# A change to a kernel

A Trainium2 kernel in raw Bass for eight cores. Each change is traced through the code before it is run; then its result is given, and at the end why.

## The inputs

From the reference program:

~~~python
D_MODEL = 1024
BATCH = 1
SEQ = 1024
DEPTH = 1
HG_HEADS = 4
HG_DK = 128
HG_DV = 128
HG_W = HG_HEADS * HG_DK
HG_VW = HG_HEADS * HG_DV
HG_CHUNK = 64
SB_HEADS = 8
SB_DH = 64
SB_W = SB_HEADS * SB_DH
DA_HEADS = 4
DA_DH = 64
DA_DV = 2 * DA_DH
DA_QK = DA_HEADS * 2 * DA_DH
DA_W = DA_HEADS * DA_DV
REL_BUCKETS = 32
REL_MAX_DIST = 128
D_FF = 2816
CONV_W = 3
Q_BLOCK = 128
N_BRANCH = 3
RMS_EPS = 1e-6
IN_SPLITS = (HG_W, HG_W, HG_VW, HG_VW,
             SB_W, SB_W, SB_W,
             DA_QK, DA_QK, DA_W,
             N_BRANCH * D_MODEL)
IN_WIDTH = sum(IN_SPLITS)
kernel_name = 'hybrid_hgrn2_stickbreak_diffattn_block'
_drawn_inputs = setup_inputs
def setup_inputs(seed: int = 0) -> dict:
    key = jax.random.key(seed)
    ks = jax.random.split(key, 18)
    def nrm(k, shape, scale):
        return jax.random.normal(k, shape, jnp.float32) * scale
    ff2 = 2 * D_FF
    return {
        'x': nrm(ks[0], (BATCH, SEQ, D_MODEL), 1.0),
        'attn_norm_w': 1.0 + nrm(ks[1], (DEPTH, D_MODEL), 0.05),
        'w_in': nrm(ks[2], (DEPTH, D_MODEL, IN_WIDTH), D_MODEL ** -0.5),
        'hgrn_lower_bounds': nrm(ks[3], (DEPTH, HG_W), 0.5),
        'hgrn_onorm_w': 1.0 + nrm(ks[4], (DEPTH, HG_DV), 0.05),
        'w_hgrn_out': nrm(ks[5], (DEPTH, HG_VW, D_MODEL), HG_VW ** -0.5),
        'w_sb_out': nrm(ks[6], (DEPTH, SB_W, D_MODEL), SB_W ** -0.5),
        'diff_lambda': nrm(ks[7], (DEPTH, 4, DA_DH), 0.1),
        'diff_onorm_w': 1.0 + nrm(ks[8], (DEPTH, DA_DV), 0.05),
        'w_diff_out': nrm(ks[9], (DEPTH, DA_W, D_MODEL), DA_W ** -0.5),
        'rel_bias': nrm(ks[10], (REL_BUCKETS, DA_HEADS), 0.5),
        'w_out': nrm(ks[11], (DEPTH, D_MODEL, D_MODEL), D_MODEL ** -0.5),
        'ffn_norm_w': 1.0 + nrm(ks[12], (DEPTH, D_MODEL), 0.05),
        'w_up': nrm(ks[13], (DEPTH, D_MODEL, ff2), D_MODEL ** -0.5),
        'conv_w': nrm(ks[14], (DEPTH, CONV_W, ff2), CONV_W ** -0.5),
        'conv_b': nrm(ks[15], (DEPTH, ff2), 0.01),
        'w_down': nrm(ks[16], (DEPTH, D_FF, D_MODEL), D_FF ** -0.5),
        'final_norm_w': 1.0 + nrm(ks[17], (D_MODEL,), 0.05),
    }
def setup_inputs(seed=0):
    import zlib
    import numpy as np
    out = dict(_drawn_inputs(seed))
    spreads = {}
    factors = {'hgrn_onorm_w': 3.697, 'conv_b': 8.0, 'diff_onorm_w': 3.813, 'ffn_norm_w': 3.15}
    for name, (base, spread) in spreads.items():
        noise = np.random.default_rng([zlib.crc32(name.encode()), seed]).standard_normal(out[name].shape)
        drawn = base * np.exp(spread * noise) if base else spread * noise
        out[name] = __import__('jax').numpy.asarray(drawn.astype(out[name].dtype))
    for name, factor in factors.items():
        out[name] = (out[name] * factor).astype(out[name].dtype)
    return out
~~~

## The kernel

This version passes the check below. Parts that the changes do not touch are left out, as marked.

~~~python
from contextlib import ExitStack
import math
import numpy as np
import concourse.bass as bass
from concourse import mybir
F32 = mybir.dt.float32
F32R = mybir.dt.float32r
I32 = mybir.dt.int32
ALU = mybir.AluOpType
ACT = mybir.ActivationFunctionType
AX = mybir.AxisListType
CORES = 8
P = 128
S = 1024
D = 1024
KT = D // P
HALF = 512
NT = S // P
HALO = 2
HALO_ROWS = 32
NQ = P + HALO
OWN = slice(HALO, NQ)
HEADS = 4
DH = 64
BT = 512 // P
LEVELS = 7
STEPS = LEVELS + 1
FT = 2816 // P
DOWN_LAG = 3
EPS = 1e-6
NEG = -1e30
CAUSAL = 3 * NEG
EXP_CAP = 40.0
QK_SCALE = DH ** -0.5
HG_SCALE = P ** -0.5
LAM_INIT = 0.8 - 0.6 * math.exp(0.0)
BUCKETS, MAX_DIST = 32, 128
# ... lines 38 to 45 left out
OWN_FIRST, OWN_BETWEEN = 4, 3
X_SLOT = (0, 1, 2, 3, 4, 2, 3, 0)
NORMS = (2, 3, 0, 4, 1, 5, 6, 7)
PAST = S - P
ASC = S + 1
DESC = 2 * P - 1
ROW = ASC + DESC
HG, SB, DA = range(3)
LEFT, RIGHT, BOTH = range(3)
W_IN = {"hq": 0, "hf": 4, "hv": 8, "hg": 12, "sq": 16, "sk": 20, "sv": 24, "dq": 28, "dk": 32, "dv": 36, "gate": 40}
SLOTS, LATE_SLOTS = 4, 3
RAW_SLOTS, W_RAW, K_RAW, V_RAW, A_RAW = 9, 8, 8, 1, 4
BANKS = 4
# ... lines 59 to 76 left out
    for kind, args in mlp_sequence():
# ... lines 78 to 80 left out
AT = {u: n for n, u in enumerate(UNITS)}
def own_after(q):
    units = [(kind, u) for kind in "QG" for u in range(4)]
    at = q - OWN_FIRST
# ... lines 85 to 97 left out
    add = lambda kind, args, unit, parts=KT: groups.append((kind, args, AT[unit], parts))
    values = lambda b, w: [add("V", (b, half, i), ("in", W_IN[w] + 2 * (half == RIGHT))) for half, i in value_order(b)]
    col = lambda w, u: ("in", W_IN[w] + u)
    for q in range(CHUNKS):
        for half in [half for half, i in value_order(HG) if i == q]:
            add("V", (HG, half, q), ("in", W_IN["hv"] + 2 * (half == RIGHT)), KT if q >= RAW_CHUNKS else 2 * KT)
        for kind, u in own_after(q):
# ... lines 105 to 133 left out
GROUPS = make_groups()
GROUP_AT = {(kind, args): g for g, (kind, args, _, _) in enumerate(GROUPS)}
def last_unit(g, part):
    kind, args, unit, parts = GROUPS[g]
    if kind == "V":
        b, half, i = args
# ... lines 140 to 142 left out
    if kind in ("F", "K"):
# ... lines 144 to 147 left out
def used_events():
    at = {AT["down", f]: ("down_ps", f + 1) for f in range(FT)}
# ... lines 150 to 153 left out
USED = used_events()
# ... lines 155 to 161 left out
LATE = SPLIT_OF[AT["down", 0]]
def before(i):
    size, first = (SLOTS, 0) if i < LATE else (LATE_SLOTS, LATE)
# ... lines 165 to 167 left out
def lo_by(i):
    return "dve" if i < SLOTS else "pool"
# ... lines 170 to 177 stand in the diff
    waiting, consumed = [], set()
    def parts_of(*names, together=1):
        out = []
        for first in range(0, len(names), together):
            block = names[first:first + together]
            counts = [1 if name[0] == "down" else GROUPS[GROUP_AT[name]][3] for name in block]
            for part, name in [(part, name) for part in range(counts[0]) for name in block]:
# ... lines 185 to 188 left out
                unit, count = (AT["down", name[1][0]], 1) if down else (GROUPS[g][2], last_unit(g, part))
# ... lines 190 to 192 left out
                at = state["split"]
# ... lines 194 to 205 left out
    def run(parts, between=()):
        between = list(between)
        for n, steps in enumerate(parts):
            while between and between[0][0] <= n:
                order.append(between.pop(0)[1])
            order.extend(steps)
        order.extend(step for _, step in between)
    def wide(steps):
        return [(at if at <= 16 else 16 + (at - 16) // 2 if at <= 112 else at - 48, step) for at, step in steps]
    values = lambda b: parts_of(*[("V", (b, half, i)) for half, i in value_order(b)])
# ... lines 216 to 223 left out
        at = lambda n, *steps: [(n, step) for step in steps]
# ... lines 225 to 265 left out
    run(values(SB), wide(
        [(3, ("hg_state", 2)), (20, ("hg_halo", 2)), (20, ("hg_turn", 3))] + levels[:1]
        + levels[1:2] + [(30, ("hg_state", 3))] + levels[2:4] + [(41, ("hg_halo", 3))] + levels[4:]))
    order.append(("sb_setup",))
# ... lines 270 to 277 stand in the diff
    da = [(4, ("da_bias",)), (5, ("da_halo", 0)), (4, ("da_halo_exp",)), (9, ("da_logits", 0, 0)), (3, ("da_halo_norm",)),
          (6, ("da_logits", 0, 1)), (4, ("da_exp", 0)), (6, ("da_halo", 1)), (10, ("da_comb", 0)), (18, ("da_turn", 0))]
# ... lines 280 to 299 left out
    run(mlp, [(len(mlp) - at, ("up_tail", 2 * FT + n)) for n, at in enumerate((3,))])
    order.append(("norm3",))
    assert not waiting
    return order
# ... lines 304 to 316 stand in the diff
    for at, step in enumerate(ORDER):
        step_at[step] = at
    group_end = {}
    for g, (_, _, unit, parts) in enumerate(GROUPS):
# ... lines 321 to 326 left out
    slot = 0
    free = []
    for count, at in ((RAW_SLOTS, lambda i: 0),
                      (W_RAW, lambda i: group_end[SPLITS[LATE - SLOTS + i // 2]]),
                      (K_RAW, lambda i: step_at["da_logits", HEADS - 1, 1]),
                      (V_RAW, lambda i: step_at["da_pv", HEADS - 1]),
                      (A_RAW, lambda i: step_at["evac", GROUP_AT["y", (DA, KT - 1)]])):
# ... lines 334 to 338 left out
        at, slot = min(free)
# ... lines 340 to 345 left out
PLACES, ISSUED_AT = make_places()
def product(eng, out, a_hi, a_lo, b_hi, b_lo, start, stop):
    eng.matmul(out, a_hi, b_hi, start=start, stop=False, skip_group_check=True)
    eng.matmul(out, a_hi, b_lo, start=False, stop=False, skip_group_check=True)
    return eng.matmul(out, a_lo, b_hi, start=False, stop=stop, skip_group_check=True)
def f32(ap):
    return ap.bitcast(F32)
def at_least(eng, sem, value):
    if value > 0:
        eng.wait_ge(sem, value)
# ... lines 356 to 359 left out
const_in rows_in sb_const_in done evacuated hi_act hi_pool lo_dve lo_pool
sq_ok sq_half sq_sum_ok xw_ok ss_ok ln_ok rstd_ok col_ps col_ln col_ok y_ok hT_hi hT_lo ones_ok own_ok own_in head_in0 head_in1 halo_in levels_in x_own_in final_in
v_hi values_out q_hi zeroed
sg_ok abs_ok exp_ok lnf_ok logf_ok tiny_ok scan_ok arg_ok hg_x krow_ps turned krow_ok
# ... lines 364 to 370 stand in the diff
c0_ok c1_ok silu_ok a_ok a_hi a_lo down_ps sq3_ok mean3_ok ln3_ok r3_ok yw3_ok y3_dve y3_act stored
"""
def program(nc, dram, out):
    with ExitStack() as outer:
# ... lines 375 to 377 left out
        bias_rows = nc.dram_tensor("bias_rows", [HEADS, ROW], F32).ap()
        def sb(ctx, name, shape, dt=F32):
            return ctx.enter_context(nc.sbuf_tensor(name, shape, dt))
# ... lines 381 to 387 left out
        ident = sb(stay, "ident", [P, P])
# ... lines 389 to 402 left out
        def filler(ctx, name, columns):
            sb(ctx, name, [P, columns])
        region_a, region_b = ExitStack(), ExitStack()
# ... lines 406 to 409 left out
        with ExitStack() as start:
# ... lines 411 to 414 left out
            hot = sb(start, "hot", [BUCKETS, ROW + HEADS])
            lam4 = sb(start, "lam4", [P, 4, DH])
        with ExitStack() as hg:
# ... lines 418 to 423 left out
            sg, later = oT[HG], oT[SB][:].rearrange("p h q -> p (h q)")
# ... lines 425 to 428 left out
            krow = sb(hg, "hg_krow", [1, P])
            levels = sb(hg, "hg_levels", [P, STEPS, P], I32)
# ... lines 431 to 447 stand in the diff
        da_q = sb(region_a, "da_q", [P, HEADS, 2, NQ], F32R)
        hq = sb(region_a, "da_hq", [P, HEADS, HALO_ROWS])
        bias = sb(region_a, "da_bias", [P, 2, S])
        bias_h = sb(region_a, "da_bias_h", [P, S])
# ... lines 452 to 461 left out
        flip = lg[:, 0, HALF:HALF + P]
        filler(region_a, "a_rest", 2 * KT * S - (2 * HEADS * NQ + HEADS * HALO_ROWS + 6 * S + NT * NQ
                                                 + NT * 8 + 3 * KT * NQ + 2 * HEADS * NQ + HEADS * P + 2 * NQ))
        filler(region_b, "v_kept", 2 * NT * 4 * P)
# ... lines 466 to 472 stand in the diff
        x2 = sb(region_b, "x2", [P, KT, NQ])
        sq2 = sb(region_b, "sq2", [P, KT, NQ])
        h2 = sb(region_b, "h2", [P, KT, NQ])
        c = sb(region_b, "c", [P, C_SLOTS, 2, P])
# ... lines 477 to 487 left out
        ps = [outer.enter_context(nc.psum_tensor(f"ps{i}", [P, 2 * HALF], F32)) for i in range(4)]
        bank = lambda b: ps[b // 2][:, (b % 2) * HALF:(b % 2 + 1) * HALF]
        T0, T1 = ps[2], ps[3]
        keys = lambda u: (k01, k23)[u // 2][:, u % 2]
        block = outer.enter_context(nc.Block())
        s = sem
        g_of = lambda kind, *args: GROUP_AT[kind, args]
# ... lines 495 to 498 left out
        xslot = lambda l: (hge[:, 0:HALF], hge[:, HALF:S], logf[:, 0:HALF])[l % 3]
        kq = logf[:, HALF:S]
# ... lines 501 to 506 stand in the diff
                if slot < count:
                    return tiles[:, slot]
                slot -= count
        def x_of(q):
            return xr[X_SLOT[q]][:]
        def x_loaded(eng, q):
            eng.wait_ge(x_in[X_SLOT[q]], 16 if q < X_SLOTS else 32)
        def raw_loaded(eng, n):
            eng.wait_ge(raw_in[n % IN_FLIGHT], 16 * (n // IN_FLIGHT + 1))
# ... lines 516 to 518 left out
        def out_wait(eng, g):
            count = sum(is_plain(n) == is_plain(g) for n in range(g + 1))
            eng.wait_ge(s["values_out" if is_plain(g) else "evacuated"], count)
        def used_wait(eng, n):
            signal, count = USED[n]
# ... lines 524 to 538 left out
        def _(sp):
# ... lines 540 to 585 left out
            for at, step in enumerate(ORDER):
# ... lines 587 to 589 left out
                elif kind == "rows":
                    sp.wait_ge(s["row_ok"], 3)
                    sp.dma_start(bias_rows, rowmask[:]).then_inc(s["rows_out"], 16)
                elif kind == "hg_gate":
                    sp.wait_ge(s["rows_out"], 16)
                    sp.wait_ge(s["hT_lo"], CHUNKS)
                    sp.dma_start(levels[:], dram["hg_levels"]).then_inc(s["levels_in"], 16)
# ... lines 597 to 609 stand in the diff
                        src = bias_rows[0, r % 2:r % 2 + PAST]
                        src = bass.AP(src.tensor, src.offset, [[ROW, HEADS], [1, PAST]])
                        sp.dma_start(bias_h[r:r + (HEADS - 1) * HALO_ROWS + 1:HALO_ROWS, P:S], src).then_inc(s["halo_in"], 16)
# ... lines 613 to 616 left out
                elif kind == "x_own":
                    sp.wait_ge(s["da_pv"], HEADS)
# ... lines 619 to 630 left out
        def _(pool):
            pool.memset(ones[:], 1.0).then_inc(s["ones_ok"], 1)
            def copy(out_ap, in_ap):
                return pool.tensor_scalar(out_ap, in_ap, 1.0, 0.0, ALU.mult, ALU.add)
# ... lines 635 to 647 left out
            for step in ORDER:
# ... lines 649 to 653 left out
                elif kind == "hg_gate":
# ... lines 655 to 659 left out
                    out_wait(pool, g_of("V", HG, RIGHT, 0))
                    copy(v_own[:], v_plain[:, 0, 0]).then_inc(s["zeroed"], 1)
                elif kind == "hg_diag":
                    pool.wait_ge(s["arg_ok"], HEADS)
# ... lines 664 to 686 stand in the diff
                    pool.memset(hq[:], 0.0)
                    pool.memset(bias_h[:, P:S], 0.0).then_inc(s["zeroed"], 1)
                    pool.memset(bias_h[:, 0:P], CAUSAL)
                elif kind == "da_bias":
                    pool.wait_ge(s["halo_in"], 16 * 5)
                    pool.tensor_tensor(bias_h[:, P:S], bias_h[:, P:S], pad[:, P:S], ALU.add).then_inc(s["pad_ok"], 1)
# ... lines 693 to 704 left out
        def _(act):
            act.preload_act_table_set(EXP_LN)
            def split_hi(n):
                if hi_by(n) == "act":
                    make_hi(act, n)
                    act.activation(ring(n, 0), raw_of(SPLITS[n]), ACT.Copy).then_inc(s["hi_act"], 1)
            def evacuate(g):
                kind, args = GROUPS[g][:2]
                ps_g = bank(g % BANKS)
                if kind == "V":
                    b, half, i = args
                    act.wait_ge(s["done"], g + 1)
# ... lines 717 to 723 stand in the diff
                        act.wait_ge(s["zeroed"], 2)
                    if b == HG and i < RAW_CHUNKS:
                        act.wait_ge(s["col_ok"], i + 1)
                        act.activation(v_plain[:, i, 0, cols], ps_g, ACT.Identity, scale=column[:, i:i + 1]).then_inc(s["values_out"], 1)
                    elif b != SB:
                        act.activation(v_plain[:, i, 0, cols], ps_g, ACT.Copy).then_inc(s["values_out"], 1)
                    else:
                        act.activation(v[:, i, 0, cols], ps_g, ACT.Copy).then_inc(s["v_hi"], 1)
# ... lines 732 to 745 stand in the diff
                    cols = slice(HALF * h, HALF * (h + 1))
                    act.wait_ge(s["done"], g + 1)
                    at_least(act, s["turned"], u)
                    act.activation(hge[:, cols], ps_g, ACT.Abs).then_inc(s["abs_ok"], 1)
                    act.wait_ge(s["abs_ok"], n + 1)
                    act.activation(hge[:, cols], hge[:, cols], ACT.Exp, scale=-1.0).then_inc(s["exp_ok"], 1)
                    act.wait_ge(s["exp_ok"], n + 1)
                    act.activation(hge[:, cols], hge[:, cols], ACT.Ln, bias=1.0).then_inc(s["lnf_ok"], 1)
                    if h == 1:
                        out_wait(act, g)
                        act.activation(f128[:, u:u + 1], logf[:, P:P + 1], ACT.Exp).then_inc(s["tiny_ok"], 1)
                        act.activation(k128[:, u:u + 1], hge[:, P:P + 1], ACT.Exp, scale=-1.0).then_inc(s["tiny_ok"], 1)
# ... lines 758 to 773 stand in the diff
                    act.wait_ge(s["zeroed"], 4)
                    act.activation(da_q[:, u, 0], ps_g[:, 0:NQ], ACT.Copy, scale=QK_SCALE)
                    for h in range(2):
                        rows = slice(DH * h, DH * (h + 1))
                        act.activation(hq[rows, u, HALO * h:HALO * (h + 1)], ps_g[rows, 0:HALO], ACT.Copy,
                                       scale=QK_SCALE).then_inc(s["q_hi"], 1)
                elif kind == "out":
                    d = args[0]
                    out_wait(act, g)
# ... lines 783 to 785 left out
            def up(n):
                if n < 2 * FT:
# ... lines 788 to 792 left out
                    act.activation(c[:, f % C_SLOTS, i], bank(g % BANKS)[:, OWN], ACT.Identity, bias=taps[:, 3:4],
                                   scale=taps[:, 2:3]).then_inc(s["c0_ok"], 1)
# ... lines 795 to 802 left out
            def finish(b, part):
# ... lines 804 to 820 left out
                for i in range(2):
                    act.activation(r[:, 2 * i:2 * i + 2], bank(4 + i)[:, 0:2 * NQ].rearrange("p (h q) -> p h q", h=2), ACT.Ln,
                                   bias=eps, scale=1.0 / P).then_inc(s["fin_ln"], 1)
# ... lines 824 to 846 stand in the diff
                        act.activation(oT[SB][rows, u], bank(7)[rows, cols], ACT.Copy).then_inc(s["so_hi"], 1)
            for step in ORDER:
                kind, args = step[0], step[1:]
                if kind == "hi":
# ... lines 851 to 977 left out
        def _(dve):
# ... lines 979 to 983 left out
            def evacuate(g):
                kind, args = GROUPS[g][:2]
                ps_g = bank(g % BANKS)
                if is_plain(g):
                    return
                if kind == "V" or kind == "K":
                    dve.wait_ge(s["v_hi"], HI_GROUPS.index(g) + 1)
                    if kind == "V":
                        b, half, i = args
                        cols = value_cols(half)
                        dst, src, ps_g = v[:, i, 1, cols], v[:, i, 0, cols], ps_g[:, 0:cols.stop - cols.start]
# ... lines 995 to 1002 stand in the diff
                elif kind == "up":
                    up(2 * args[0] + args[1])
                else:
                    dve.wait_ge(s["done"], g + 1)
                    if kind == "Q":
                        queries(g, *args)
                    elif kind == "G":
                        dve.tensor_copy(sg[:, args[1]], ps_g[:, 0:NQ]).then_inc(s["evacuated"], 1)
                    elif kind == "gate":
                        dve.tensor_copy(sig[:, args[0]], ps_g[:, 0:NQ]).then_inc(s["evacuated"], 1)
                    elif kind == "y":
                        merge(g, *args)
                    else:
# ... lines 1016 to 1019 left out
                        dve.tensor_tensor(x2[:, d], ps_g[:, 0:NQ], x_own[:, d], ALU.add).then_inc(s["evacuated"], 1)
            def queries(g, b, u):
                ps_g = bank(g % BANKS)
                if b == HG:
# ... lines 1024 to 1037 stand in the diff
            def log_gates(g, u, h):
                n = 2 * u + h
                ps_g = bank(g % BANKS)
                cols = slice(HALF * h, HALF * (h + 1))
# ... lines 1042 to 1044 left out
                dve.scalar_tensor_tensor(out=logf[:, cols], in0=ps_g, scalar=0.0, in1=hge[:, cols], op0=ALU.min,
                                         op1=ALU.subtract).then_inc(s["logf_ok"], 1)
# ... lines 1047 to 1068 left out
                dve.tensor_tensor(target, banks, sig[:, 2 * p:2 * p + 2], ALU.mult).then_inc(s["evacuated"], 2)
# ... lines 1070 to 1125 left out
            def finish(b, part):
# ... lines 1127 to 1135 left out
                if b == HG:
                    dve.wait_ge(s["sg_ok"], 1)
                    dve.tensor_tensor(r, r, sg[:], ALU.mult).then_inc(s["fin_rg"], 1)
                    dve.wait_ge(s["fin_rg"], 1)
# ... lines 1140 to 1163 stand in the diff
                dve.wait_ge(s["mx_ok"], u + 1)
                dve.tensor_scalar(nm, mx, -1.0, None, ALU.mult).then_inc(s["nm_ok"], 1)
            def difference(u):
# ... lines 1167 to 1170 left out
                dve.tensor_tensor(rl, rs[:, 1:2], neg_lam, ALU.mult).then_inc(s["comb_ok"], 1)
# ... lines 1172 to 1305 left out
        def _(pe):
            def own_product(g, n, kt, moving, first, last):
                return pe.matmul(bank(g % BANKS)[:, 0:NQ], raw_of(n)[:, kt], moving, start=first, stop=last, skip_group_check=True)
            def raw_values(g, part):
# ... lines 1310 to 1314 left out
                return pe.matmul(bank(g % BANKS)[:, cols], x_of(q)[:, k], raw_of(unit)[:, k], start=k == 0, stop=k == KT - 1,
                                 skip_group_check=True)
            def part_of(g, part):
                kind, args, n, parts = GROUPS[g]
                first, last = part == 0, part == parts - 1
                ps_g = bank(g % BANKS)
# ... lines 1321 to 1325 left out
                elif first:
                    if is_split(n):
                        split_wait_all(SPLIT_OF[n] + (0 if kind != "V" else 3 if args[1] == BOTH else 1))
                    else:
                        raw_loaded(pe, n)
                if kind == "V" and args[0] == HG and args[2] < RAW_CHUNKS:
                    pass
                elif kind == "V":
# ... lines 1334 to 1340 stand in the diff
                    mm = product(pe, ps_g[:, 0:tiles * P], hT[:, part, 0, rows], hT[:, part, 1, rows], w_hi, w_lo, first, last)
                elif kind in "FK":
                    cols = slice(HALF * args[-1], HALF * (args[-1] + 1))
                    mm = product(pe, ps_g, ring(SPLIT_OF[n], 0)[:, part], ring(SPLIT_OF[n], 1)[:, part], hT[:, part, 0, cols],
# ... lines 1345 to 1368 left out
            def down(f):
# ... lines 1370 to 1373 left out
                for half in range(2):
                    cols = slice(HALF * half, HALF * (half + 1))
                    w_hi, w_lo = (flat(ring(n, part))[:, cols] for part in range(2))
                    mm = product(pe, T1[:, cols], a_hl[:, f, 0], a_hl[:, f, 1], w_hi, w_lo, False, last)
                    if half == 1 or last:
                        mm.then_inc(s["down_ps"], 1)
            def split_wait_all(n):
# ... lines 1381 to 1432 stand in the diff
                if kind == "mm":
                    part_of(*args)
                elif kind == "down":
                    down(*args)
                elif kind == "column":
# ... lines 1438 to 1440 left out
                    for i in range(PARTIAL):
                        mm = pe.matmul(bank(6 + q)[:, 0:1], sq[:, q, i], ones[:, 0:1], start=i == 0, stop=i == PARTIAL - 1,
                                       skip_group_check=True)
# ... lines 1444 to 1575 left out
                elif kind == "da_pv":
# ... lines 1577 to 1583 left out
                    for j in range(NT):
                        mm = pe.matmul(bank(6)[:, 0:NQ], v_plain[:, j, 0, cols], wT[:, j], start=j == 0, stop=j == NT - 1,
                                       skip_group_check=True)
                    mm.then_inc(s["da_pv"], 1)
                elif kind == "norm2":
# ... lines 1589 to 1593 left out
                    for d in range(KT):
                        pe.matmul(T1[:, P * d:P * (d + 1)], x2[:, d, OWN], ident[:], start=P * d % HALF == 0, stop=False,
                                  skip_group_check=True)
def host_constants():
    i = np.arange(P)
    key, query = i[:, None], i[None, :]
# ... lines 1600 to 1611 stand in the diff
    scaled = np.log(np.maximum(n, 1).astype(np.float32) / exact) / math.log(MAX_DIST / exact)
    large = np.minimum(exact + (scaled * (BUCKETS - exact)).astype(np.int32), BUCKETS - 1)
    bucket = np.where(n < exact, n, large)
    hot = (np.arange(BUCKETS)[:, None] == bucket[None, :]).astype(np.float32)
# ... lines 1616 to 1622 left out
    pick = np.zeros((P, 2 * HEADS), np.float32)
    for u in range(HEADS):
        for h in range(2):
# ... lines 1626 to 1632 stand in the diff
    return w.reshape(r // P, P, c // P, P).transpose(2, 1, 0, 3)
# ... lines 1634 to 1656 left out
    for core in range(CORES):
        first = P * core
        earlier = x[:first][::-1]
        rows = np.concatenate([x[first:first + P], earlier, np.zeros((PAST - first, D), x.dtype)])
        own = np.concatenate([rows[P:P + HALO][::-1], rows[:P]])
# ... lines 1662 to 1667 left out
    dram = {n: nc.dram_tensor("in_" + n, v.shape, mybir.dt.from_np(v.dtype), kind="ExternalInput").ap()
            for n, v in maps[0].items()}
# ... lines 1670 to 1672 left out
    own = [r.results[core]["out0"] for core in range(CORES)]
    return np.ascontiguousarray(np.concatenate(own))[None]
~~~

## The check

Each version is built for the chip and then run in the instruction-level simulator with its race detector on. The run must end, and the outputs must be finite and agree with the reference within bounds. A version can fail by a data race, a semaphore race, a deadlock, NaN or inf, wrong values, a read of memory that it has not written, or a refusal by the build. The simulator fills memory that was never written with NaN and refuses most reads of bytes that still belong to an earlier tile. The race detector takes semaphore waits and drains, with what follows from them, as order. Queue order serves between TensorE's matmuls and transposes, except in the row-tile case below; on another engine it does not order a compute instruction's write after an earlier compute instruction's read, whatever the distance. It also counts as data races, when nothing orders them, two engines on one PSUM bank and 32-partition quadrant, reads included; two matmuls from different row tiles of one tiling mode into one bank and quadrant; and two Pool instructions in which different Q7 cores both read or both write the same 16 partitions, the cores being counted from each operand's start partition. A wait on an engine's compute instruction covers its earlier compute instructions. Most reads of SBUF or PSUM bytes last written under another tensor's name are refused, padding included.

## Change 1, to the kernel above

~~~diff
--- before.py
+++ after.py
@@ -170,8 +170,18 @@
 def count_to(by, engine, i):
     return sum(by(m) == engine for m in range(i + 1))
 def is_plain(g):
-    return GROUPS[g][0] == "V" and GROUPS[g][1][0] != SB
+    kind, args = GROUPS[g][:2]
+    return (kind == "V" and args[0] != SB) or (kind == "K" and args[0] == SB)
 HI_GROUPS = [g for g, group in enumerate(GROUPS) if group[0] in "VK" and not is_plain(g)]
+def key_rows(j):
+    if j in (0, NT - 1):
+        return slice(P * j, P * (j + 1))
+    first = P + 2 * P * ((j - 1) // 2) + (j - 1) % 2
+    return slice(first, first + 2 * P - 1, 2)
+def tiles_in(k):
+    return len(SB_BLOCKS[k % NB])
+def paired(k):
+    return sum(tiles_in(n) == 2 for n in range(k + 1))
 def make_order():
     order = []
     state = {"split": 0, "used": 0, "part": 0, "hi": 0}
@@ -270,8 +280,8 @@
     run(parts_of(("Q", (SB, 0)), ("K", (SB, 0, 0)), ("K", (SB, 0, 1))))
     for u in range(1, 4):
         run(parts_of(("K", (SB, u, 0)), ("Q", (SB, u)), ("K", (SB, u, 1))),
-            [(at, ("sb", NT * (u - 1) + j)) for j, at in enumerate((2, 5, 8, 10, 16, 18, 20, 22) if u == 1 else (2, 4, 6, 9, 15, 18, 20, 22))])
-    run(values(DA), [(7 + 4 * j, ("sb", NT * 3 + j)) for j in range(NT + SB_TAIL)])
+            [(at, ("sb", NB * (u - 1) + b)) for b, at in enumerate((2, 6, 11, 17, 21))])
+    run(values(DA), [(at, ("sb", NB * 3 + b)) for b, at in enumerate((5, 14, 23, 31, 39, 46, 52, 58, 64, 70))])
     run(parts_of(*[("K", (DA, u, h)) for u in range(4) for h in range(2)]))
     order.append(("da_load",))
     run(parts_of(*[("Q", (DA, u)) for u in range(4)]))
@@ -304,13 +314,15 @@
 HI_GAP = 3
 DA_FIRST, DA_REST = 24, 24
 LO_LAG = 8
+SB_BLOCKS = ((0,), (1, 2), (3, 4), (5, 6), (7,))
+NB = len(SB_BLOCKS)
+SB_STEPS = HEADS * NB
+MASKED = 2
 TRI, REST, W_EXP, W_LO, PV = 2, 3, 3, 4, 5
-SB_TAIL = PV
 SIG_TILES = ((0, 2 * KT), (2 * KT, 3 * KT))
 NZ, NE, NS, NW = 5, 2, 3, 3
 C_SLOTS = 4
 SILU_LAG, A_LAG, A_HI_LAG, A_LO_LAG = 1, 1, 2, 2
-MASK_COLS = 5 * P + 4 * NQ
 ORDER = make_order()
 def make_places():
     step_at = {}
@@ -364,7 +376,7 @@
 xT_ok state_ps s129_ok s128_ok halo_ps kq_ok step_ps lev_d lev_e lev_x keep_ok
 qe_e qe_ok inter_ps intra_ps o_ok
 fin_sq fin_ss fin_ln fin_r fin_rg fin_o
-mask_ok z_ok zc_ok cap_ok e_ok l_ok sp_ok sp_hi sp_lo tri_ok rest_ok sarg_ok w_ok w_hi w_lo pv_ok so_hi
+mask_ok z_ok zc_dve zc_act cap_ok e_ok l_ok sp_ok both_ok near_ok sp_hi sp_lo tri_ok rest_ok sarg_ok w_ok w_hi w_lo pv_ok so_hi
 row_ps row_ok rows_out lam_step flip_ps bias_own pad_ok lg_ps lg_ok mx_ok nm_ok p_ok comb_ok w_ready
 halo_turned halo_copied halo_put da_turned wT_act wT_dve da_pv da_o
 sig_ok m_sum sq2_ok ss2_ok ln2_ok r2_ok h2_ok
@@ -431,17 +443,19 @@
             by_head = lambda ap: ap.rearrange("p (h t) -> p h t", h=HEADS)
             score = by_head(suffix[:, 0:HALF])
             hg_o = by_head(hge[:, 0:HEADS * NQ])
-        q_bd = sb(region_b, "sb_q", [P, 2, 2, 2 * NQ], F32R)
+        q_sb = sb(region_b, "sb_q", [P, 2, NQ])
         masks = sb(region_b, "sb_masks", [P, 5, P], F32R)
-        negmask = sb(region_b, "sb_negmask", [P, 2, 2 * NQ], F32R)
+        negmask = sb(region_b, "sb_negmask", [P, 3, NQ])
+        with ExitStack() as scratch:
+            k_sb = sb(scratch, "k_sb", [P, 2, S])
+            zc = sb(scratch, "sb_zc", [P, NZ, 2, 2 * NQ])
+            e = sb(scratch, "sb_e", [P, NE, 2, 2 * NQ])
+            sp_hl = sb(scratch, "sb_sp", [P, NS, 2, 2 * NQ], F32R)
+            w_hl = sb(scratch, "sb_w", [P, NW, 2, 2, 2 * NQ], F32R)
+        with ExitStack() as scratch:
+            sb(scratch, "below_masks", [P, 2 * S])
+            mask_raw = sb(scratch, "sb_mask_raw", [P, 5, P])
         k01 = sb(region_b, "k01", [P, 2, 2, S], F32R)
-        with ExitStack() as scratch:
-            zc = sb(scratch, "sb_zc", [P, NZ, 2 * NQ])
-            e = sb(scratch, "sb_e", [P, NE, 2 * NQ])
-            sp_hl = sb(scratch, "sb_sp", [P, NS, 2, 2 * NQ], F32R)
-            w_hl = sb(scratch, "sb_w", [P, NW, 2, 2 * NQ], F32R)
-        with ExitStack() as scratch:
-            mask_raw = sb(scratch, "sb_mask_raw", [P, MASK_COLS])
         k23 = sb(region_b, "k23", [P, 2, 2, S], F32R)
         region_b.close()
         region_a.close()
@@ -466,7 +480,7 @@
         pad = sb(region_b, "da_pad", [P, S])
         m = sb(region_b, "m", [P, KT, NQ])
         region_b.close()
-        filler(region_b, "below_k", 2 * NT * 4 * P + 2 * 2 * 2 * NQ + 5 * P + 2 * 2 * NQ)
+        filler(region_b, "below_k", 2 * NT * 4 * P + S + KT * NQ)
         raw_k = sb(region_b, "raw_k", [P, K_RAW, KT, P])
         region_b.close()
         x_own = sb(region_b, "x_own", [P, KT, NQ])
@@ -501,6 +515,20 @@
         flat = lambda ap: ap.rearrange("p c t -> p (c t)")
         def ring(i, part):
             return W[:, i % SLOTS, part] if i < LATE else W_late[:, (i - LATE) % LATE_SLOTS, part]
+        def last_use(eng, k):
+            if k % NB < NB - 1:
+                eng.wait_ge(s["rest_ok"], sum(n % NB < NB - 1 for n in range(k + 1)))
+            else:
+                eng.wait_ge(s["tri_ok"], k + 1)
+        def of_tiles(ap, k):
+            return ap[:, 0:tiles_in(k)]
+        def logits(k):
+            n = tiles_in(k)
+            return T0.rearrange("p (h n) -> p h n", h=2)[:, :, 0:n * NQ].rearrange("p h (t q) -> p t h q", t=n)
+        def logits_wait(eng, k):
+            masked = k % NB < MASKED
+            count = sum((n % NB < MASKED) == masked for n in range(k + 1))
+            eng.wait_ge(s["zc_dve" if masked else "zc_act"], count)
         def raw_of(n):
             slot = PLACES[n]
             for tiles, count in ((raw, RAW_SLOTS), (raw_w, W_RAW), (raw_k, K_RAW), (raw_v, V_RAW), (raw_a, A_RAW)):
@@ -597,13 +625,14 @@
                 elif kind == "sb_setup":
                     sp.wait_ge(s["fin_o"], 1)
                     sp.dma_start(mask_raw[:], dram["sb_masks"]).then_inc(s["sb_const_in"], 16)
+                    sp.dma_start(negmask[:], dram["sb_neg"]).then_inc(s["sb_const_in"], 16)
                 elif kind == "da_load":
                     sp.wait_ge(s["done"], past_k)
                     src = bias_rows[0, ASC:ASC + P]
                     src = bass.AP(src.tensor, src.offset, [[1, P], [ROW, HEADS], [1, P]])
                     sp.dma_start(hankel, src).then_inc(s["own_in"], 16)
                     sp.dma_start(flip, dram["flip"]).then_inc(s["own_in"], 16)
-                    sp.wait_ge(s["pv_ok"], HEADS * NT)
+                    sp.wait_ge(s["pv_ok"], SB_STEPS)
                     sp.dma_start(pad[:], dram["pad"]).then_inc(s["halo_in"], 16)
                     sp.wait_ge(s["zeroed"], 4)
                     for r in range(4):
@@ -664,23 +693,26 @@
                     pool.memset(suffix[:, 0:HALF], 0.0).then_inc(s["zeroed"], 1)
                 elif kind == "sb_setup":
                     pool.wait_ge(s["fin_o"], 1)
-                    pool.memset(f32(q_bd[:]), 0.0)
-                    pool.wait_ge(s["sb_const_in"], 16)
-                    copy(masks[:], mask_raw[:, 0:5 * P].rearrange("p (n t) -> p n t", n=5))
-                    copy(negmask[:], mask_raw[:, 5 * P:MASK_COLS].rearrange("p (n t) -> p n t", n=2)).then_inc(s["mask_ok"], 1)
+                    pool.wait_ge(s["sb_const_in"], 32)
+                    copy(masks[:], mask_raw[:]).then_inc(s["mask_ok"], 1)
                 elif kind == "sb":
                     k = args[0]
                     i = k - W_EXP
-                    if 0 <= i < HEADS * NT:
+                    if 0 <= i < SB_STEPS:
                         pool.wait_ge(s["w_ok"], i + 1)
                         at_least(pool, s["pv_ok"], i - NW + 1)
-                        copy(w_hl[:, i % NW, 0], zc[:, i % NZ]).then_inc(s["w_hi"], 1)
-                    if k < HEADS * NT:
+                        copy(of_tiles(w_hl[:, i % NW, 0], i), of_tiles(zc[:, i % NZ], i)).then_inc(s["w_hi"], 1)
+                    if k < SB_STEPS:
                         pool.wait_ge(s["sp_ok"], k + 1)
-                        at_least(pool, s["rest_ok"], k - NS + 1)
-                        copy(sp_hl[:, k % NS, 0], e[:, k % NE]).then_inc(s["sp_hi"], 1)
+                        total = e[:, k % NE, tiles_in(k) - 1]
+                        if tiles_in(k) == 2:
+                            pool.tensor_tensor(total, total, e[:, k % NE, 0], ALU.add).then_inc(s["both_ok"], 1)
+                            pool.wait_ge(s["both_ok"], paired(k))
+                        if k >= NS:
+                            last_use(pool, k - NS)
+                        copy(sp_hl[:, k % NS, 0], total).then_inc(s["sp_hi"], 1)
                         pool.wait_ge(s["sp_hi"], k + 1)
-                        pool.tensor_tensor(sp_hl[:, k % NS, 1], e[:, k % NE], f32(sp_hl[:, k % NS, 0]),
+                        pool.tensor_tensor(sp_hl[:, k % NS, 1], total, f32(sp_hl[:, k % NS, 0]),
                                            ALU.subtract).then_inc(s["sp_lo"], 1)
                 elif kind == "da_load":
                     pool.wait_ge(s["done"], past_k)
@@ -717,7 +749,7 @@
                     if b == SB and (half, i) in ((LEFT, 0), (BOTH, 2)):
                         act.wait_ge(s["state_ps"], 2 if half == LEFT else HEADS)
                     if b == DA and i == 0:
-                        act.wait_ge(s["pv_ok"], 2 * NT if half == LEFT else HEADS * NT)
+                        act.wait_ge(s["pv_ok"], 2 * NB if half == LEFT else SB_STEPS)
                     cols = value_cols(half)
                     ps_g = ps_g[:, 0:cols.stop - cols.start]
                     if b == SB and i == 0 and half == LEFT:
@@ -732,14 +764,14 @@
                 elif kind == "K":
                     b, u, h = args
                     act.wait_ge(s["done"], g + 1)
+                    cols = slice(HALF * h, HALF * (h + 1))
                     if b == SB:
                         act.wait_ge(s["fin_o"], 1)
-                        at_least(act, s["z_ok"], NT * (u - 1))
+                        at_least(act, s["z_ok"], NB * (u - 1))
+                        act.activation(k_sb[:, u % 2, cols], ps_g, ACT.Copy).then_inc(s["values_out"], 1)
                     else:
-                        act.wait_ge(s["pv_ok"], HEADS * NT)
-                    cols = slice(HALF * h, HALF * (h + 1))
-                    slot = k01[:, u % 2] if b == SB else keys(u)
-                    act.activation(slot[:, 0, cols], ps_g, ACT.Copy).then_inc(s["v_hi"], 1)
+                        act.wait_ge(s["pv_ok"], SB_STEPS)
+                        act.activation(keys(u)[:, 0, cols], ps_g, ACT.Copy).then_inc(s["v_hi"], 1)
                 elif kind == "F":
                     u, h = args
                     n = 2 * u + h
@@ -758,16 +790,6 @@
                         act.wait_ge(s["arg_ok"], u + 1)
                         act.activation(key4[:, u], hge[:, 0:P], ACT.Exp)
                         act.activation(hge[:, P:S], hge[:, P:S], ACT.Exp).then_inc(s["hg_x"], 1)
-                elif kind == "Q" and args[0] == SB:
-                    u = args[1]
-                    act.wait_ge(s["done"], g + 1)
-                    if u == 0:
-                        act.wait_ge(s["mask_ok"], 1)
-                    at_least(act, s["z_ok"], NT * (u - 1))
-                    for h in range(2):
-                        rows, cols = slice(DH * h, DH * (h + 1)), slice(NQ * h, NQ * (h + 1))
-                        act.activation(q_bd[rows, u % 2, 0, cols], ps_g[rows, 0:NQ], ACT.Copy,
-                                       scale=QK_SCALE).then_inc(s["q_hi"], 1)
                 elif kind == "Q" and args[0] == DA:
                     u = args[1]
                     act.wait_ge(s["done"], g + 1)
@@ -824,23 +846,25 @@
                 act.wait_ge(s["fin_ln"], 2 * n)
                 act.activation(r, r, ACT.Exp, scale=-0.5).then_inc(s["fin_r"], 1)
             def stick(k):
-                K = HEADS * NT
-                if k < K:
+                if k < SB_STEPS and k % NB >= MASKED:
                     act.wait_ge(s["z_ok"], k + 1)
                     at_least(act, s["w_lo"], k - NZ + 1)
-                    act.activation(zc[:, k % NZ], bank(4 + k % 2)[:, 0:2 * NQ], ACT.Copy).then_inc(s["zc_ok"], 1)
+                    out = of_tiles(zc[:, k % NZ], k).rearrange("p t (h q) -> p t h q", h=2)
+                    act.activation(out, logits(k), ACT.Copy).then_inc(s["zc_act"], 1)
                 i = k - W_EXP
-                if 0 <= i < K:
+                if 0 <= i < SB_STEPS:
                     act.wait_ge(s["sarg_ok"], i + 1)
-                    act.activation(zc[:, i % NZ], zc[:, i % NZ], ACT.Exp).then_inc(s["w_ok"], 1)
-                if k < K:
+                    w = of_tiles(zc[:, i % NZ], i)
+                    act.activation(w, w, ACT.Exp).then_inc(s["w_ok"], 1)
+                if k < SB_STEPS:
                     act.wait_ge(s["cap_ok"], k + 1)
-                    act.activation(e[:, k % NE], e[:, k % NE], ACT.Exp).then_inc(s["e_ok"], 1)
+                    e_k = of_tiles(e[:, k % NE], k)
+                    act.activation(e_k, e_k, ACT.Exp).then_inc(s["e_ok"], 1)
                     act.wait_ge(s["e_ok"], k + 1)
-                    act.activation(e[:, k % NE], e[:, k % NE], ACT.Ln, bias=1.0).then_inc(s["l_ok"], 1)
+                    act.activation(e_k, e_k, ACT.Ln, bias=1.0).then_inc(s["l_ok"], 1)
                 i = k - PV
-                if i >= 0 and i % NT == NT - 1:
-                    u = i // NT
+                if i >= 0 and i % NB == NB - 1:
+                    u = i // NB
                     act.wait_ge(s["pv_ok"], i + 1)
                     for h in range(2):
                         rows, cols = slice(DH * h, DH * (h + 1)), slice(NQ * h, NQ * (h + 1))
@@ -995,8 +1019,7 @@
                     else:
                         b, u, h = args
                         cols = slice(HALF * h, HALF * (h + 1))
-                        slot = k01[:, u % 2] if b == SB else keys(u)
-                        dst, src = slot[:, 1, cols], slot[:, 0, cols]
+                        dst, src = keys(u)[:, 1, cols], keys(u)[:, 0, cols]
                     dve.tensor_tensor(dst, ps_g, f32(src), ALU.subtract).then_inc(s["evacuated"], 1)
                 elif kind == "F":
                     log_gates(g, *args)
@@ -1024,14 +1047,11 @@
                     dve.tensor_scalar(q4[:, u], ps_g[:, OWN], HG_SCALE, None, ALU.mult)
                     dve.tensor_scalar(q_halo[:, u], ps_g[:, 0:HALO], HG_SCALE, None, ALU.mult).then_inc(s["evacuated"], 1)
                 elif b == SB:
+                    dve.wait_ge(s["fin_o"], 1)
+                    at_least(dve, s["z_ok"], NB * (u - 1))
+                    dve.tensor_scalar(q_sb[:, u % 2], ps_g[:, 0:NQ], QK_SCALE, None, ALU.mult).then_inc(s["evacuated"], 1)
+                else:
                     dve.wait_ge(s["q_hi"], 2 * u + 2)
-                    for h in range(2):
-                        rows, cols = slice(DH * h, DH * (h + 1)), slice(NQ * h, NQ * (h + 1))
-                        lo = dve.scalar_tensor_tensor(out=q_bd[rows, u % 2, 1, cols], in0=ps_g[rows, 0:NQ], scalar=QK_SCALE,
-                                                      in1=f32(q_bd[rows, u % 2, 0, cols]), op0=ALU.mult, op1=ALU.subtract)
-                    lo.then_inc(s["evacuated"], 1)
-                else:
-                    dve.wait_ge(s["q_hi"], 8 + 2 * u + 2)
                     lo = dve.scalar_tensor_tensor(out=da_q[:, u, 1], in0=ps_g[:, 0:NQ], scalar=QK_SCALE, in1=f32(da_q[:, u, 0]),
                                                   op0=ALU.mult, op1=ALU.subtract)
                     lo.then_inc(s["evacuated"], 1)
@@ -1140,24 +1160,38 @@
                 onorm = hg_onorm if b == HG else da_onorm
                 dve.scalar_tensor_tensor(out=oT[b][:], in0=o, scalar=onorm, in1=r, op0=ALU.mult, op1=ALU.mult).then_inc(s["fin_o"], 1)
             def stick(k):
-                K = HEADS * NT
-                if k < K:
-                    dve.wait_ge(s["zc_ok"], k + 1)
+                if k < SB_STEPS:
+                    z, e_k = of_tiles(zc[:, k % NZ], k), of_tiles(e[:, k % NE], k)
+                    if k % NB < MASKED:
+                        dve.wait_ge(s["z_ok"], k + 1)
+                        dve.wait_ge(s["sb_const_in"], 32)
+                        at_least(dve, s["w_lo"], k - NZ + 1)
+                        n = tiles_in(k)
+                        mask = negmask[:, k % NB:k % NB + n].rearrange("p t (o q) -> p t o q", o=1).to_broadcast([P, n, 2, NQ])
+                        dve.tensor_tensor(z.rearrange("p t (h q) -> p t h q", h=2), logits(k), mask, ALU.add).then_inc(s["zc_dve"], 1)
+                    logits_wait(dve, k)
                     at_least(dve, s["sp_lo"], k - NE + 1)
-                    dve.tensor_scalar(e[:, k % NE], zc[:, k % NZ], EXP_CAP, None, ALU.min).then_inc(s["cap_ok"], 1)
+                    at_least(dve, s["near_ok"], paired(k - NE))
+                    dve.tensor_scalar(e_k, z, EXP_CAP, None, ALU.min).then_inc(s["cap_ok"], 1)
+                i = k - TRI + 1
+                if 0 <= i < SB_STEPS and tiles_in(i) == 2:
+                    dve.wait_ge(s["both_ok"], paired(i))
+                    dve.tensor_tensor(zc[:, i % NZ], zc[:, i % NZ], e[:, i % NE], ALU.subtract).then_inc(s["near_ok"], 1)
                 i = k - TRI
-                if 0 <= i < K:
+                if 0 <= i < SB_STEPS:
                     dve.wait_ge(s["tri_ok"], i + 1)
-                    dve.tensor_tensor(zc[:, i % NZ], zc[:, i % NZ], bank(6)[:, 0:2 * NQ],
-                                      ALU.subtract).then_inc(s["sarg_ok"], 1)
+                    at_least(dve, s["near_ok"], paired(i))
+                    z_i = of_tiles(zc[:, i % NZ], i)
+                    later = bank(6)[:, 0:2 * NQ].rearrange("p (o n) -> p o n", o=1).to_broadcast([P, tiles_in(i), 2 * NQ])
+                    dve.tensor_tensor(z_i, z_i, later, ALU.subtract).then_inc(s["sarg_ok"], 1)
                 i = k - W_LO
-                if 0 <= i < K:
+                if 0 <= i < SB_STEPS:
                     dve.wait_ge(s["w_hi"], i + 1)
-                    dve.tensor_tensor(w_hl[:, i % NW, 1], zc[:, i % NZ], f32(w_hl[:, i % NW, 0]),
-                                      ALU.subtract).then_inc(s["w_lo"], 1)
-                if k < K:
+                    hi, lo = (of_tiles(w_hl[:, i % NW, part], i) for part in range(2))
+                    dve.tensor_tensor(lo, of_tiles(zc[:, i % NZ], i), f32(hi), ALU.subtract).then_inc(s["w_lo"], 1)
+                if k < SB_STEPS:
                     dve.wait_ge(s["l_ok"], k + 1)
-                    dve.tensor_tensor(e[:, k % NE], e[:, k % NE], zc[:, k % NZ], ALU.max).then_inc(s["sp_ok"], 1)
+                    dve.tensor_tensor(e_k, e_k, z, ALU.max).then_inc(s["sp_ok"], 1)
             def negate_max(u):
                 dve.wait_ge(s["lg_ok"], 1 + 4 * u + 4)
                 dve.tensor_tensor(mx, half_mx[:, 0], half_mx[:, 1], ALU.max).then_inc(s["mx_ok"], 1)
@@ -1334,7 +1368,7 @@
                     b, half, i = args
                     if b == HG and first:
                         pe.wait_ge(s["hT_lo"], normed(i))
-                    rows = slice(P * i, P * (i + 1))
+                    rows = key_rows(i) if b == SB else slice(P * i, P * (i + 1))
                     slot = SPLIT_OF[n] % SLOTS
                     tiles = 4 if half == BOTH else 2
                     w_hi, w_lo = (W[:, slot:slot + tiles, w, part] for w in range(2))
@@ -1381,52 +1415,55 @@
                 for k in ({n, n - 1} if n else {n}):
                     split_wait(pe, k)
             def stick(k):
-                K = HEADS * NT
-                if k < K:
-                    u, j = divmod(k, NT)
-                    if j == 0:
+                if k < SB_STEPS:
+                    u, b = divmod(k, NB)
+                    if b == 0:
                         out_wait(pe, g_of("Q", SB, u))
+                        out_wait(pe, g_of("K", SB, u, 0))
+                    if b == NB // 2:
+                        out_wait(pe, g_of("K", SB, u, 1))
+                    if k == 0:
+                        pe.wait_ge(s["fin_ln"], 2)
                         pe.wait_ge(s["mask_ok"], 1)
-                        out_wait(pe, g_of("K", SB, u, 0))
-                    if j == NT // 2:
-                        out_wait(pe, g_of("K", SB, u, 1))
-                    at_least(pe, s["zc_ok"], k - 1)
-                    if k < 2:
-                        pe.wait_ge(s["fin_ln"], 2)
-                    z, k_u, tile = bank(4 + k % 2)[:, 0:2 * NQ], k01[:, u % 2], slice(P * j, P * (j + 1))
-                    mm = product(pe, z, k_u[:, 0, tile], k_u[:, 1, tile], q_bd[:, u % 2, 0], q_bd[:, u % 2, 1], True, j > 1)
-                    if j < 2:
-                        mm = pe.matmul(z, masks[:, 0], negmask[:, j], start=False, stop=True, skip_group_check=True)
+                    else:
+                        logits_wait(pe, k - 1)
+                    for n, j in enumerate(SB_BLOCKS[b]):
+                        for h in range(2):
+                            rows = slice(DH * h, DH * (h + 1))
+                            mm = pe.matmul(bank(4 + h)[:, NQ * n:NQ * (n + 1)], k_sb[rows, u % 2, key_rows(j)], q_sb[rows, u % 2],
+                                           start=True, stop=True, skip_group_check=True)
                     mm.then_inc(s["z_ok"], 1)
-                later, total = bank(6)[:, 0:2 * NQ], None
+                later = bank(6)[:, 0:2 * NQ]
                 i = k - REST
-                if 0 <= i < K:
-                    j = i % NT
+                if 0 <= i < SB_STEPS and i % NB < NB - 1:
                     pe.wait_ge(s["sarg_ok"], i + 1)
                     for part in range(2):
-                        mm = pe.matmul(later, masks[:, 2 if j == 0 else 4], sp_hl[:, i % NS, part], start=False,
-                                       stop=(j == NT - 1), skip_group_check=True)
+                        mm = pe.matmul(later, masks[:, 1 if i % NB == 0 else 3], sp_hl[:, i % NS, part], start=False, stop=False,
+                                       skip_group_check=True)
                     mm.then_inc(s["rest_ok"], 1)
                 i = k - TRI
-                if 0 <= i < K:
-                    j = i % NT
+                if 0 <= i < SB_STEPS:
+                    b = i % NB
                     pe.wait_ge(s["sp_lo"], i + 1)
                     if i == 0:
                         pe.wait_ge(s["o_ok"], 3)
+                    if b == 0:
+                        at_least(pe, s["sarg_ok"], i)
                     for part in range(2):
-                        mm = pe.matmul(later, masks[:, 1 if j == 0 else 3], sp_hl[:, i % NS, part],
-                                       start=(j == 0 and part == 0), stop=False, skip_group_check=True)
+                        mm = pe.matmul(later, masks[:, (0, 2, 2, 2, 4)[b]], sp_hl[:, i % NS, part], start=b == 0 and part == 0,
+                                       stop=b == NB - 1 and part == 1, skip_group_check=True)
                     mm.then_inc(s["tri_ok"], 1)
                 i = k - PV
                 if i >= 0:
-                    u, j = divmod(i, NT)
+                    u, b = divmod(i, NB)
                     pe.wait_ge(s["w_lo"], i + 1)
-                    if j == 0:
+                    if b == 0:
                         at_least(pe, s["so_hi"], 2 * u)
                         out_wait(pe, g_of("V", SB, *((BOTH, NT - 1) if u < 2 else (RIGHT, 1))))
                     cols = slice(P * u, P * (u + 1))
-                    mm = product(pe, bank(7)[:, 0:2 * NQ], v[:, j, 0, cols], v[:, j, 1, cols], w_hl[:, i % NW, 0],
-                                 w_hl[:, i % NW, 1], j == 0, j == NT - 1)
+                    for n, j in enumerate(SB_BLOCKS[b]):
+                        mm = product(pe, bank(7)[:, 0:2 * NQ], v[:, j, 0, cols], v[:, j, 1, cols], w_hl[:, i % NW, 0, n],
+                                     w_hl[:, i % NW, 1, n], j == 0, j == NT - 1)
                     mm.then_inc(s["pv_ok"], 1)
             for step in ORDER:
                 kind, args = step[0], step[1:]
@@ -1600,12 +1637,13 @@
     eye = np.eye(P, dtype=np.float32)
     own = (key >= query).astype(np.float32)
     past = (key <= query).astype(np.float32)
-    neg = np.zeros((P, 2, 2, NQ), np.float32)
-    neg[:, 0, :, 0:HALO] = NEG
-    neg[:, 0, :, HALO:] = np.where(key >= query, NEG, 0)[:, None]
-    neg[0:2, 1, :, 0] = NEG
-    neg[0:1, 1, :, 1] = NEG
-    sb = np.concatenate([eye, own, 1 - own, past, 1 - past, neg.reshape(P, -1)], axis=1).astype(np.float32)
+    strict = (key < query).astype(np.float32)
+    neg = np.zeros((P, 3, NQ), np.float32)
+    neg[:, 0, 0:HALO] = NEG
+    neg[:, 0, HALO:] = np.where(key >= query, NEG, 0)
+    neg[0, 1, 0:HALO] = NEG
+    neg[0, 2, 0] = NEG
+    sb = np.stack([own, 1 - own, strict, 1 - strict, past], axis=1).astype(np.float32)
     dist = np.concatenate([np.arange(-1, S), np.arange(P - 1, -P, -1)])
     n = np.maximum(dist, 0)
     exact = BUCKETS // 2
@@ -1626,7 +1664,7 @@
             for i in range(HALO):
                 sel[HALO_ROWS * u + HALO * h + i, h] = 1
                 pick[HALO_ROWS * u + HALO * h + i, HEADS * i + u] = 1
-    return {"ident": eye, "flip": np.ascontiguousarray(eye[::-1]), "sb_masks": np.ascontiguousarray(sb), "hot": hot,
+    return {"ident": eye, "flip": np.ascontiguousarray(eye[::-1]), "sb_masks": sb, "sb_neg": neg, "hot": hot,
             "row_mask": row_mask, "hg_levels": level, "sel": np.concatenate([sel, pick], axis=1)}
 def col_tiles(w):
     r, c = w.shape
~~~

### Trace

1. Hunks in order.
 - `is_plain`, `HI_GROUPS`: SB keys join `values_out`. `key_rows`, `tiles_in`, `paired` are new.
 - `make_order`: SB runs in 5 blocks per head, 20 steps plus a tail of 5.
 - Constants and semaphores: `zc_ok` splits into `zc_dve` and `zc_act`; `both_ok` and `near_ok` are new.
 - Layout: `q_bd` becomes `q_sb`. `k_sb` and two-tile `zc`, `e`, `w_hl` lie under k01/k23. `below_k` moves.
 - SP: a second setup DMA. Pool: pair sum. ACT: K copy, Q branch removed, `stick`. DVE: Q, mask add, near subtraction. PE: row-tile logits in banks 4 and 5, new suffix masks, PV per tile.
 - Host: five masks and a 3-tile `neg`.

2. Key permutation. `key_rows(1)` is 128, 130, ..., 382 and `key_rows(2)` is 129, ..., 383. Tiles 5 and 6 end at 895, and tile 7 is 896..1023. Each slice has 128 elements, and all 1024 keys are covered once. V uses the same `key_rows(i)` for SB, so weights and values match. Block 2 covers rows 384..639, crossing column 512; PE waits for K half 1 at `b == NB // 2` = 2. Block 1 ends at 383, inside half 0.

3. Are the masks still right? Past keys are reversed, so index 128 is position -1 and 129 is position -2. Halo query 0 (-2) must drop both, and query 1 (-1) only the first. `neg[0, 1, 0:HALO]` and `neg[0, 2, 0]` do exactly that.

4. Suffix algebra. Within a pair p the even key is nearer. Strict (key < m) on the pair total gives pairs before p. `near` then subtracts e[0] = sp_even from the even tile and e[1] = sp_even + sp_odd from the odd one, inclusive as needed. REST `1 - strict` completes the total. Block 0 uses own and 1 - own; block 4 uses past. Mask indices (0,2,2,2,4) and 1/3 agree with the host stack. Values hold.

5. Logits in PSUM. Both heads run at rows 0 and 64, K = 64, fp32 on both operands. Head 0 writes only bank 4 and head 1 only bank 5, so different row tiles never share a bank. Two tiles take 260 of 512 columns; a second `start=True` clears bits but nothing accumulates there. `z_ok` rides on the last matmul, and the Trainium skill's tensor-engine page says matmuls finish in program order. z(k) waits `logits_wait(k-1)`: k=1 wants `zc_dve` 1, k=2 wants `zc_dve` 2, k=3 wants `zc_act` 1, k=5 wants `zc_act` 3, k=19 wants `zc_act` 11. So PE never meets DVE or ACT in banks 4 and 5. At k=0, `fin_ln` 2 closes the HG reads.

6. zc hazards. Slot k%5 is refilled after `w_lo >= k-4`, so block k-5 is finished. Does the in-place near write race with the earlier DVE `max` read? DVE waits `both_ok`, which Pool raises after `sp_ok`, the increment on that `max`. That is a completion chain. For single tiles, sarg waits `tri_ok`, which follows `sp_lo` and `sp_ok`. Sarg on pairs waits `near_ok`.

7. e has two slots. The cap of k waits `sp_lo >= k-1` and `near_ok >= paired(k-2)`; at k=3 that is paired(1) = 1, already issued at step 2. Pool's in-place total follows `sp_ok`, and near reads it after `both_ok`.

8. sp and w slots. Pool at k=3 waits `rest_ok` 1; at k=7 the former user is block 4, which has no rest, so `tri_ok` 5 serves. Rest is issued after tri of the same block, so it covers both reads. w_hi waits `pv_ok >= i-2`, three slots.

9. Bank 6. Rest(k-3) waits `sarg_ok` k-2 before tri(k-2) adds. At a head start there is no rest, and `at_least(pe, s["sarg_ok"], i)` stands in.

10. Deadlock. In step k: PE z(k), rest(k-3), tri(k-2), pv(k-5); DVE mask, cap, near(k-1), sarg(k-2), lo(k-4), max; ACT zc, exp(k-3), exp and ln; Pool hi(k-3), pair sum, split. near(k-1) needs Pool step k-1, whose hi needs ACT exp(k-4), which needs sarg(k-4) from DVE step k-2. Rest(k-4), wanted by Pool at k-1, is at PE step k-1 and its own wait needs only DVE step k-2. No cycle appears. The final step is 15+9=24, giving pv(19).

11. Could block 2 at part 11 precede the evacuation of K half 1? The earlier passing list needed Q(u), or K(0,0), evacuated by position 2 after an eight-part group, a lag of at most 10 parts. Position 11 allows 11. For head 3 it stands at 23.

12. V for DA. LEFT waits `pv_ok` 10 = pv(9), at step 14, the end of the u=3 run, so earlier. RIGHT waits 20, at step 24, part 70. `value_order` is not printed; eight LEFT groups of eight parts would put the first RIGHT evacuation at part 72, after it.

13. Counts. ACT alone raises `values_out`. `v_hi` counts SB values and DA keys, matching `HI_GROUPS`. `q_hi` now starts at DA, so `2 * u + 2` matches. The removed memset of `q_bd` had no increment; `zeroed` stands. K, k_sb and q_sb slot reuse waits `z_ok >= NB * (u - 1)`.

14. Setup. mask_raw lies 2048 words past k_sb's start, on the first 640 words of zc. DVE's first zc write waits z(0), which waits `mask_ok`, so the Pool read is done. negmask arrives by its own DMA; Pool and DVE wait 32. New region writes follow `fin_o`, as q_sb and k_sb do explicitly.

15. Overlays by words past v. q_sb 260, masks 640, negmask 390: k01 begins at about 1290, k23 at about 5386, scratch ends at about 11658 against about 11236 formerly, about 1,690 bytes more. The total cannot be formed. pad is 0..1024 and is loaded after `pv_ok` 20. m is 1024..2064, which now covers the first 774 columns of k01, DA head 0's high part. Is m written before head 0's logits finish? Merge order is in omitted lines; merges need gates first, and the printed head-0 list places both `da_logits` early. raw_k starts at 2064, past m, and is freed only at the last `da_logits`. DA key writes into k01 and k23 wait `pv_ok` 20, so zc, e, sp and w are dead.

16. Operands. Mask add has one PSUM input; broadcasts have step 0; Pool touches SBUF only; partition starts are 0 or 64. Strided stationary operands step within a row.

17. Forecast: no failure follows from the printed lines. The riskiest new access is the in-place near write to zc, closed by `dve.wait_ge(s["both_ok"], paired(i))`. The remaining doubt is m over k01, a possible wrong value or refused read, and the unformed space total. A pass is expected.

Verdict before the run: it passes the check (chance of passing: 75 in 100).

### Result

The version passed the check.

## Why change 1 passed

A near version failed with a data race:

~~~text
RaceCondition: Single-core race (core 0)
WRITE(sb_zc) without proper synchronization with prior op READ(sb_mask_raw) which is Pool instruction #34, but this WRITE is only synchronized with Pool instructions through #33.
Prior Instruction I-604 :  PL TensorScalarPtr wait:S[sb_const_in]>=32 out=[dt.float32r@sb_masks_set:[[640, 128], [1, 640]]] in=[dt.float32@sb_mask_raw_set:[[640, 128], [1, 640]], 1, 0] op0=AluOpType.mult reverse0=False op1=AluOpType.add reverse1=False apply_transpose=False is_tensor_scalar_addr=False is_scalar_tensor_tensor=False is_tensor_tensor_scan=False negate_second_output=False  update:S[mask_ok]++1
[cut]
~~~

From that version to this one:

~~~diff
--- before.py
+++ after.py
@@ -481,5 +481,5 @@
         m = sb(region_b, "m", [P, KT, NQ])
         region_b.close()
-        filler(region_b, "below_k", 2 * NT * 4 * P + 2 * NQ + 5 * P + 3 * NQ)
+        filler(region_b, "below_k", 2 * NT * 4 * P + S + KT * NQ)
         raw_k = sb(region_b, "raw_k", [P, K_RAW, KT, P])
         region_b.close()
@@ -1172,4 +1172,5 @@
                     logits_wait(dve, k)
                     at_least(dve, s["sp_lo"], k - NE + 1)
+                    at_least(dve, s["near_ok"], paired(k - NE))
                     dve.tensor_scalar(e_k, z, EXP_CAP, None, ALU.min).then_inc(s["cap_ok"], 1)
                 i = k - TRI + 1
@@ -1424,4 +1425,5 @@
                     if k == 0:
                         pe.wait_ge(s["fin_ln"], 2)
+                        pe.wait_ge(s["mask_ok"], 1)
                     else:
                         logits_wait(pe, k - 1)
@@ -1446,5 +1448,4 @@
                     if i == 0:
                         pe.wait_ge(s["o_ok"], 3)
-                        pe.wait_ge(s["mask_ok"], 1)
                     if b == 0:
                         at_least(pe, s["sarg_ok"], i)
~~~

One place that breaks easily, as the near version shows, is the reuse of `mask_raw`'s bytes. `below_masks` is 2 × 1024 words, the size of `k_sb`, so `mask_raw` starts exactly where `sb_zc` does. Its 640 words cover slot 0 (520 words) and 120 words of slot 1.

Pool reads them in `copy(masks[:], mask_raw[:]).then_inc(s["mask_ok"], 1)`. DVE first writes `zc` in the mask add of k = 0, which waits `z_ok` 1 and `sb_const_in` 32; unless PE has first waited `mask_ok`, even the two together do not show that Pool has finished. In this version PE waits `mask_ok` under `if k == 0:`, before the matmul that raises `z_ok`, so Pool's read precedes the write through PE.

The near version put that wait under `if i == 0:` of the TRI part, first reached at k = 2, after z(0), z(1) and z(2). Its message names the pair: WRITE(sb_zc) against READ(sb_mask_raw), Pool instruction #34 (I-604, which updates `mask_ok`), with the write ordered only through #33. The message does not print the writer. The bytes of `mask_raw` lie in slots 0 and 1 of `zc`, whose first writes are DVE's mask adds of k = 0 and k = 1, and in the near version no printed wait orders either after that read. The other two hunks, the start of `raw_k` and a wait before `e` is rewritten, neither move nor order this pair.

The deciding rule is the check's, shown by the message: a write over bytes that another engine reads needs semaphore order after that read. The code supplies the overlap. The simulator pass says nothing of a chip; not run there.

The trace in hindsight. The forecast was right. Step 14 decided it: it placed `mask_raw` on the first 640 words of `zc` and closed the overlap through z(0) and `mask_ok`, the very order the near version lacked. Steps 11 and 12 rested partly on left-out lines: the evacuation lag, and `value_order`, for which eight LEFT groups were assumed. Step 13's claim that ACT alone raises `values_out` also leans on lines not printed. Step 15 left two doubts, `m` over about the first 774 columns of k01 and the space total; the build and the clean run settle both for the build and the simulator, not for a chip.

To carry over. When scratch tensors are moved so that a staging buffer lies under a working buffer, trace the first write of the working buffer back to a wait on the staging buffer's last reader. A wait for the load, or one on that reader placed in a later pipeline stage, does not order the write.
